# A change to a kernel

A Trainium2 kernel in raw Bass. Each change is traced through the code before it is run; then its result is given, and at the end why.

## The inputs

From the reference program:

~~~python
D_MODEL = 2048
BATCH = 1
SEQ = 256
DEPTH = 2
N_EVEN = (DEPTH + 1) // 2
N_ODD = DEPTH // 2
N_MEM = 256
ROPE_THETA = 500000.0
ROT_FRAC = 4
EPS = 1e-6
Q_BLOCK = 128
MLA_HEADS = 8
MLA_Q_RANK = 512
MLA_KV_RANK = 256
MLA_NOPE = 128
MLA_ROPE = 64
MLA_V = 128
MOBA_HEADS = 8
MOBA_DH = 128
MOBA_BLOCK = 256
MOBA_TOPK = 3
MOBA_QCHUNK = 32
SWA_HEADS = 16
SWA_KV_HEADS = 2
SWA_DH = 64
SWA_WINDOW = 128
DIL_HEADS = 6
DIL_DH = 128
DIL_PATTERNS = ((128, 1), (512, 4), (2048, 16))
MEM_HEADS = 4
MEM_DH = 128
MEMQ_W = MEM_HEADS * MEM_DH
EVEN_VW = MLA_HEADS * MLA_V + MOBA_HEADS * MOBA_DH + MEMQ_W
EVEN_SPLITS = (MLA_Q_RANK, MLA_KV_RANK, MLA_ROPE, 3 * MOBA_HEADS * MOBA_DH, MEMQ_W, EVEN_VW)
EVEN_IN = sum(EVEN_SPLITS)
ODD_VW = SWA_HEADS * SWA_DH + DIL_HEADS * DIL_DH + MEMQ_W
ODD_SPLITS = ((SWA_HEADS + 2 * SWA_KV_HEADS) * SWA_DH, 3 * DIL_HEADS * DIL_DH, MEMQ_W, ODD_VW)
ODD_IN = sum(ODD_SPLITS)
GRID_W = 64
CTX_LEN = 256
N_MIXERS = 2
N_LRU = (DEPTH + 1) // 2
def setup_inputs(seed=0):
    out = dict(first_inputs(seed))
    for name, value in second_inputs(seed + 1).items():
        if name != "x":
            out[name + "_2"] = value
    return out
def setup_inputs(seed=0):
    import zlib
    import numpy as np
    out = dict(_drawn_inputs(seed))
    spreads = {}
    factors = {'ev_norm_g': 8.0,
     'ev_q_norm_g': 8.0,
     'ev_kv_norm_g': 8.0,
     'ev_mem_norm_g': 8.0,
     'od_norm_g': 8.0,
     'od_sinks': 33.362,
     'od_mem_norm_g': 8.0,
     'final_norm_g': 2.807,
     'lru_conv_b_2': 3.117,
     'lru_gate_b_2': 25.695,
     'att_q_norm_2': 8.0,
     'att_k_norm_2': 8.0,
     'att_lambda_2': 6.981,
     'att_subln_2': 4.822}
    for name, (base, spread) in spreads.items():
        noise = np.random.default_rng([zlib.crc32(name.encode()), seed]).standard_normal(out[name].shape)
        drawn = base * np.exp(spread * noise) if base else spread * noise
        out[name] = __import__('jax').numpy.asarray(drawn.astype(out[name].dtype))
    for name, factor in factors.items():
        out[name] = (out[name] * factor).astype(out[name].dtype)
    return out
~~~

## The kernel

This version passes the check below. Parts that the changes do not touch are left out, as marked.

~~~python
import math
from contextlib import ExitStack
import numpy as np
import concourse.bass as bass
from concourse import mybir
F32 = mybir.dt.float32
F32R = mybir.dt.float32r
ACT = mybir.ActivationFunctionType
ALU = mybir.AluOpType
AX = mybir.AxisListType.X
P = 128
SEQ = 256
D = 2048
KT = D // P
TT = SEQ // P
EPS = 1e-6
# ... lines 17 to 44 left out
GROUPS = 4
LRU_C = 8.0
LAM_INIT = 0.8 - 0.6 * math.exp(-0.3 * 1)
CHUNK = 512
SLOTS = 4
# ... lines 50 to 58 left out
NCONST = _lay_consts()
NCONST_ALL = CONSTS["mla"][0]
# ... lines 61 to 108 left out
UNIT0 = {}
# ... lines 110 to 114 left out
    UNIT0[_name] = len(LO_BY)
# ... lines 116 to 120 left out
def multiplied(stage, c):
    return UNIT0[stage] + (c + 1) * CHUNK_UNITS[stage]
CHUNK0 = {"mkv0": 0, "mkv1": 2, "ev_a": 4, "ev_b": 6, "uq": 18, "ukv": 21, "od_b": 25, "od_c": 37}
RES0 = {"ev_out": 0, "od_out": 4, "lru_out": 8, "att_out": 12}
class Heads:
    def __init__(self, name, n0, turns, kind, q, k, v, gate, y0, mask, scale, mod_layer, mod_chunk0, mod0, mem=None, sink=None):
# ... lines 127 to 130 left out
        self.mem, self.sink = mem, sink
# ... lines 132 to 147 left out
def build(nc, t, consts, out):
    ctx = ExitStack()
    with ctx:
# ... lines 151 to 154 left out
        PS = ctx.enter_context(nc.psum_tensor("ps", [P, 8, CHUNK], F32))
        X = sb("x_res", [P, TT, D])
        CST = sb("consts", [P, NCONST_ALL])
# ... lines 158 to 161 left out
        ST = sb("stats", [P, 9, 4])
        HS = sb("head_stats", [P, 2, 16])
        SC = sb("scalars", [P, 512])
# ... lines 165 to 179 left out
        BUF = sb("second_block", [P, 17536])
        FTH = sb("features_hi", [P, KT, 2 * SEQ], F32R)
        FTL = sb("features_lo", [P, KT, 2 * SEQ], F32R)
# ... lines 183 to 197 left out
        ident = const("ident")
# ... lines 199 to 202 left out
        MEMX = MEMB[:].rearrange("p (t d) -> p t d", t=TT)
# ... lines 204 to 212 left out
        QS = a_qs.rearrange("p (a t c) -> p a t c", a=2, t=TT)
        KS = a_ks.rearrange("p (a t c) -> p a t c", a=2, t=TT)
        QKT = a_qkt.rearrange("p (a c) -> p a c", a=2)
        QRT = a_qrt.rearrange("p (a c) -> p a c", a=2)
        S = a_s.rearrange("p (a t c) -> p a t c", a=2, t=TT)
        PT = a_pt.rearrange("p (a c) -> p a c", a=2)
        YS = a_ys.rearrange("p (a t c) -> p a t c", a=2, t=TT)
        ROT_A, ROT_B = a_s[:, 0:512], a_s[:, 512:1024]
        MODS_EV, MODS_OD = HB[:, TT * EV_W:TT * EV_W + CHUNK], a_qrt
        NM, LS, RL, ES, SN = (HS[:, :, j:j + 2] for j in (0, 2, 4, 6, 8))
        XN, CN, CX = (BUF[:, j * TT * D:(j + 1) * TT * D].rearrange("p (t d) -> p t d", t=TT) for j in range(3))
        FG = BUF[:, 12288:12288 + D]
        TMP_B = BUF[:, 14336:16384].rearrange("p (j c) -> p j c", j=4)
        YL = BUF[:, 0:KT * 2 * SEQ].rearrange("p (k s) -> p k s", s=2 * SEQ)
        l_xc, l_gw, l_ri, SG, l_hs, LAF, LWF = carve(BUF, 8192, (1024, 1024, 2048, 512, 1024, 1024, 1024))
        XC = l_xc.rearrange("p (b c s) -> p b c s", b=2, c=2)
        GW = l_gw.rearrange("p (b j d) -> p b j d", b=2, j=4)
# ... lines 230 to 234 left out
        LTAB = SC[:, 164:164 + 18 * 12].rearrange("p (k j) -> p k j", j=12)
# ... lines 236 to 241 stand in the diff
        def DIAG(j):
            first = (16384 if j < 8 else D) + (j % 2) * 512
            return BUF[:, first:first + 512].rearrange("p (k d) -> p k d", k=4)
        d_qk, d_v, d_g, d_y, d_qkt, d_e, d_pt, d_os = carve(BUF, 0, (3072, 2048, 1024, 4096, 3072, 2048, 1024, 1024))
        RQK = d_qk.rearrange("p (t c) -> p t c", t=6)
        RV = d_v.rearrange("p (t c) -> p t c", t=4)
        RG = d_g.rearrange("p (t c) -> p t c", t=2)
        DYT = d_y.rearrange("p (k s) -> p k s", s=SEQ)
        DQK = d_qkt.rearrange("p (h c) -> p h c", h=4)
        DE = d_e.rearrange("p (a c s) -> p a c s", a=2, c=2)
        DPT = d_pt.rearrange("p (a c) -> p a c", a=2)
        OS = d_os.rearrange("p (t c) -> p t c", t=TT)
# ... lines 254 to 256 left out
        DYH, DYL = FTH[:, :, 0:SEQ], FTL[:, :, 0:SEQ]
        s_const, s_consta, s_rows, s_mem, s_x, s_bc, s_ctx, s_fg, s_cx2, s_out = map(sem, (
            "const_loaded", "first_const_loaded", "vector_rows_loaded", "mem_loaded", "x_loaded", "bcast_loaded",
            "ctx_loaded", "final_g_loaded", "ctx_loaded_again", "out_stored"))
# ... lines 261 to 267 stand in the diff
        s_stg, s_t1, s_qk, s_sc, s_sm, s_mx, s_ex, s_pt, s_pe, s_o, s_rl, s_ys, s_yt, s_yh, s_ye = map(sem, (
# ... lines 269 to 271 left out
        s_sk, s_sk2, s_l2 = map(sem, ("sink_shifted", "sink_max", "sink_added"))
# ... lines 273 to 279 stand in the diff
            "lru_ix", "lru_b", "lru_scan", "lru_sum", "lru_y", "lru_block_vectors"))
        s_yhi, s_ylo = map(sem, ("y_hi", "y_lo"))
        s_dg, s_gb, s_gbe = map(sem, ("gate_diag", "gate_bcast", "gate_bcast_ready"))
        s_dqe, s_dstep, s_tstep, s_pstep, s_dm, s_dp0, s_qn = map(sem, (
            "diff_chunk_evicted", "diff_head_step", "diff_tail_step", "diff_prep_step", "diff_qk_ms", "diff_qk_root", "diff_qk_normal"))
        s_e1, s_e2, s_e3, s_e4, s_e5, s_e8, s_e9, s_e10, s_e11, s_oe = map(sem, (
            "diff_qk_transposed", "diff_qk_ready", "diff_scores", "diff_max", "diff_exp", "diff_weights",
            "diff_w_transposed", "diff_w_ready", "diff_o", "diff_o_ready"))
        s_om, s_or, s_oy, s_dyt, s_dye = map(sem, ("diff_o_ms", "diff_o_root", "diff_y", "diff_y_transposed", "diff_y_ready"))
# ... lines 289 to 294 stand in the diff
        def lo_made(U, i=None, per=0, turns=0):
            pool, before = LO_BY[U]
            stage0 = max(u0 for u0 in UNIT0.values() if u0 <= U)
            a_turn = sum(LO_BY[u][0] == pool for u in range(stage0, stage0 + per))
            return s_lop if pool else s_lo, at(before + 1 - turns * a_turn, i, a_turn)
# ... lines 300 to 305 stand in the diff
                    src = t[name] if layer is None else t[name][layer]
                    while len(src.shape) > 1:
                        src = src.rearrange("a b -> (a b)") if len(src.shape) == 2 else src.rearrange("a b c -> (a b) c") \
# ... lines 309 to 316 stand in the diff
                if U + per >= SLOTS:
# ... lines 318 to 328 stand in the diff
                    for u in range(KT // 2):
# ... lines 330 to 337 stand in the diff
                unit(UNIT0["ev_a"] + 8 + u, t["ev_w_in"][0], 2 * u, 2, EV_CKV, EV_LAT - EV_CKV)
            chunk_loop("ev_b", t["ev_w_in"][0], EV_LAT, EV_W // CHUNK)
# ... lines 340 to 353 left out
            def lru_units(i):
                loop = i is not None
                for b in range(2):
                    n = sp.snap(i * 2 + b) if loop else b
                    for part in range(2):
                        for half in range(2):
                            U = UNIT0["lru_in"] + b * 4 + part * 2 + half
# ... lines 361 to 372 left out
            def att_units(i=None):
                for j in range(4):
                    for u in range(8):
                        unit(UNIT0["att_in"] + j * 8 + u, t["att_w_in_2"][0], u * 2, 2, j * D if i is None else i * CHUNK + j * D,
                             CHUNK, i, 32)
# ... lines 378 to 384 stand in the diff
                sp.dma_start(ov[:, :, c * CHUNK:(c + 1) * CHUNK], X[:, :, c * CHUNK:(c + 1) * CHUNK]).then_inc(s_out, 16)
            sp.wait_ge(s_out, 64)
        @block.tensor
        def _(pe):
            def split_ready(U, i=None, per=0):
                pe.wait_ge(*lo_made(U, i, per))
            def multiply(U, k0, nk, kt, n, tiles, x, i=None, per=0, hold=None):
                split_ready(U, i, per)
                wh, wl = (W[:, U % SLOTS, 0:nk * n].rearrange("p (k n) -> p k n", k=nk) for W in (WH, WL))
                for k in range(k0, k0 + nk):
                    for m, bank in tiles:
                        if hold is not None and k == k0 and m == hold[0]:
                            pe.wait_ge(*hold[1])
                        xh, xl = x(k, m)
                        for j, (a, w) in enumerate(((xh, wh), (xh, wl), (xl, wh))):
                            mm = pe.matmul(PS[:, bank, 0:n], a, w[:, k - k0, :], start=(k == 0 and j == 0), stop=(k == kt - 1 and j == 2))
                mm.then_inc(s_wused, 1)
            def product(stage, c, kt, n, tiles, x, i=None, per=0):
                units = -(-kt // 2)
                for u in range(units):
                    multiply(UNIT0[stage] + c * units + u, 2 * u, min(2, kt - 2 * u), kt, n, tiles, x, i, per)
# ... lines 406 to 419 left out
            def to_features(rows, first=0, count=8, before=None):
                for j in range(first, first + count):
                    q = fills[0]
                    if q >= 4:
                        pe.wait_ge(s_tmp, q - 3)
                    if before is not None:
                        before(j)
                    for k in range(2):
                        for tt in range(TT):
                            col = (k * TT + tt) * P
                            mm = pe.transpose(PS[:, 4 + q % 4, col:col + P], rows(tt, 2 * j + k), ident)
                    mm.then_inc(s_xt, 1)
                    fills[0] += 1
            def tiles_of(rows):
                return lambda tt, k: rows[:, tt, k * P:(k + 1) * P]
            def features_ready(ahead=0):
                pe.wait_ge(s_xl, fills[0] - ahead)
# ... lines 437 to 582 left out
            residual("od_out", OD_VW // P)
            pe.wait_ge(s_re, RES0["lru_out"])
            pe.wait_ge(s_xn, 1)
# ... lines 586 to 592 stand in the diff
                    pe.wait_ge(s_xc, n(1))
                    for part in range(2):
                        if part:
                            pe.wait_ge(s_gs, n(1))
# ... lines 597 to 602 stand in the diff
                                for j, (W, x) in enumerate(((WH, FTH), (WH, FTL), (WL, FTH))):
                                    mm = pe.matmul(PS[:, part * 2 + b, :], W[:, U % SLOTS, w], x[:, kk, :],
                                                   start=(kk == 0 and j == 0), stop=(kk == KT - 1 and j == 2))
                            mm.then_inc(s_wused, 1)
# ... lines 607 to 609 left out
                    for j in range(4):
                        mm = pe.matmul(PS[:, 4 + j, :], GW[:, b, j, :], XC[:, b, :, :].rearrange("p c s -> p (c s)"),
                                       start=True, stop=True)
                    mm.then_inc(s_gt, 1)
            def gate_row(j, bank, held):
                if held:
                    pe.wait_ge(s_gbe, held)
                pe.wait_ge(s_dg, j + 1)
# ... lines 618 to 645 stand in the diff
            def att_unit(i, u):
                part, v = divmod(u, 8)
                hold = None
                if part == 0:
                    tiles = [(2, 0), (3, 1)]
# ... lines 651 to 688 left out
            def weights_transposes(i, s):
# ... lines 690 to 692 left out
                for kt in range(4):
                    mm = pe.transpose(PS[:, 6, kt * P:(kt + 1) * P], DE[:, s % 2, 0, kt * P:(kt + 1) * P], ident)
                mm.then_inc(s_e9, 1)
            def weights_values(i, s):
                pe.wait_ge(s_e10, i * 8 + (s + 1))
                if s >= 1:
                    pe.wait_ge(s_oe, i * 8 + s)
                j = s // 2
                for kt in range(4):
# ... lines 702 to 726 stand in the diff
                scores(i, 0)
                for s in range(8):
                    att_unit(i, 2 * s)
# ... lines 730 to 732 left out
                    att_unit(i, 2 * s + 1)
                    weights_values(i, s)
# ... lines 735 to 765 stand in the diff
            act.dma_start(QG, t["att_q_norm_2"][0].unsqueeze(0).to_broadcast([P, 64])).then_inc(s_bc, 16)
# ... lines 767 to 769 left out
            def hi(U, n=UNIT, i=None, per=0):
                act.wait_ge(s_w[U % SLOTS], landed(U, i, per))
# ... lines 772 to 774 left out
            def his(stage, units, n=UNIT, i=None, per=0):
                for u in units:
                    hi(UNIT0[stage] + u, n, i, per)
            def squares(r, rows, junk):
                for j, row in enumerate(rows):
# ... lines 780 to 785 stand in the diff
            fills = [0]
            def scale_features(scale, shift, tmp, first=0, count=8):
                for j in range(first, first + count):
                    q = fills[0]
                    fills[0] += 1
                    act.wait_ge(s_xt, q + 1)
                    if q >= 4:
                        act.wait_ge(s_xl, q - 3)
                    for k in range(2):
                        ins = act.activation(tmp[:, q % 4, k * SEQ:(k + 1) * SEQ], PS[:, 4 + q % 4, k * SEQ:(k + 1) * SEQ], ACT.Identity,
                                             scale=scale(2 * j + k), bias=0.0 if shift is None else shift(2 * j + k))
                    ins.then_inc(s_tmp, 1)
# ... lines 798 to 838 left out
            def token_tiles(rows):
                return [rows[:, tt, :] for tt in range(TT)]
# ... lines 841 to 941 left out
            act.dma_start(CX, t["ctx_2"].rearrange("b (t p) d -> p (b t) d", p=P)).then_inc(s_ctx, 16)
            act.dma_start(FG, t["final_norm_g"].unsqueeze(0).to_broadcast([P, D])).then_inc(s_fg, 16)
            his("mod_last", range(4, 8))
            his("od_out", range(0, 13))
            act.wait_ge(s_ctx, 16)
# ... lines 947 to 967 stand in the diff
                act.wait_ge(s_y, n(2))
                for j in range(4):
                    act.activation(RI[:, j, :], PS[:, 4 + j, :], ACT.Sigmoid, bias=BV[:, b % 2, 5 + j:6 + j])
                act.activation(SG, PS[:, 2 + b % 2, :], ACT.Sigmoid).then_inc(s_sg, 1)
                act.wait_ge(s_sg, n(2))
# ... lines 973 to 975 left out
                    ins = act.activation(LW[:, d, :], RI[:, 2 * d, :], ACT.Tanh, scale=BV[:, b % 2, 9 + d:10 + d])
# ... lines 977 to 982 stand in the diff
                    for u in range(1, 4):
                        hi(ahead + u, UNIT, i, 8)
            with act.Fori(0, KT // 2 - 1) as i:
                for b in range(2):
# ... lines 987 to 1015 stand in the diff
                       None if isinstance(i, int) else i, 32)
            def take_chunk(i, part, dest, tiles, bank, silu=False):
                act.wait_ge(s_wused, i * 32 + (UNIT0["att_in"] + 32 + 8 * part + 8))
# ... lines 1019 to 1021 left out
            def exponentials(i, s):
                act.wait_ge(s_e4, i * 8 + (s + 1))
                for c in range(2):
                    ins = act.activation(DE[:, s % 2, c, :], PS[:, 4 + c, :], ACT.Exp, bias=NM[:, s % 2, c:c + 1],
                                         accum_out=LS[:, s % 2, c:c + 1])
                ins.then_inc(s_e5, 1)
            def weights_out(i, s):
                act.wait_ge(s_e9, i * 8 + (s + 1))
                act.copy(DPT[:, s % 2, :], PS[:, 6, :]).then_inc(s_e10, 1)
# ... lines 1031 to 1041 stand in the diff
                act.copy(DQK[:, j, 0:CHUNK], PS[:, 2, :])
                act.copy(DQK[:, j, CHUNK:CHUNK + SEQ], PS[:, 3, 0:SEQ]).then_inc(s_e2, 1)
            def projections_behind(i, heads):
# ... lines 1045 to 1048 left out
                att_hi(i, [21, 22, 23])
                act.wait_ge(s_dm, i + 2)
# ... lines 1051 to 1064 stand in the diff
            with act.Fori(0, GROUPS - 1) as i:
# ... lines 1066 to 1073 left out
                        take_chunk(i, 0, RQK[:, 4:6, :], 2, 0)
# ... lines 1075 to 1096 stand in the diff
        def _(dve):
            steps = [0]
            def link(ins):
                steps[0] += 1
                ins.then_inc(s_dve, 1)
                dve.wait_ge(s_dve, steps[0])
# ... lines 1103 to 1106 left out
            def los(stage, units, n=UNIT, i=None, per=0):
                for u in units:
                    lo(UNIT0[stage] + u, n, i, per)
            def mean_square(r, widths):
                dve.wait_ge(s_sq, SQUARED[r])
                first = 0
                for n, width in widths:
# ... lines 1114 to 1119 stand in the diff
            fills = [0]
            def split_features(dest_hi, dest_lo, tmp, first=0, count=8):
                for j in range(first, first + count):
                    q = fills[0]
                    fills[0] += 1
                    dve.wait_ge(s_tmp, q + 1)
                    src, h = tmp[:, q % 4, :], dest_hi(j)
                    if len(h.shape) == 3:
                        src = src.rearrange("p (k s) -> p k s", k=2)
                    dve.tensor_copy(h, src).then_inc(s_xh, 1)
                    dve.wait_ge(s_xh, q + 1)
                    dve.tensor_tensor(out=dest_lo(j), in0=src, in1=h.bitcast(F32), op=ALU.subtract).then_inc(s_xl, 1)
# ... lines 1132 to 1348 left out
            def normalized(dest, rows, r):
                dve.wait_ge(s_rs, r + 1)
                for tt in range(TT):
                    ins = dve.tensor_scalar(dest[:, tt, :], rows[:, tt, :], ST[:, r, tt:tt + 1], None, ALU.mult)
                ins.then_inc(s_xn, 1)
# ... lines 1354 to 1360 left out
            normalized(CN, CX, 4)
            los("od_out", range(22, 31))
# ... lines 1363 to 1376 stand in the diff
            rstd(6, 2)
            normalized(XN, X, 6)
# ... lines 1379 to 1398 left out
            def recur(n):
# ... lines 1400 to 1411 left out
                dve.tensor_tensor(out=HSC[:, 0, :], in0=HSC[:, 0, :], in1=HSC[:, 1, :], op=ALU.add).then_inc(s_hsum, 1)
# ... lines 1413 to 1418 stand in the diff
                dve.sem_inc(s, n)
# ... lines 1420 to 1426 left out
            conv(block_n(KT - 1), 1)
# ... lines 1428 to 1449 stand in the diff
                    ins = dve.tensor_tensor(out=scratch[:, m * CHUNK:(m + 1) * CHUNK], in0=PS[:, bank + m, :], in1=gates[m][:, cols], op=ALU.mult)
                ins.then_inc(s_rh, 1)
                dve.wait_ge(s_rh, q + 1 - RES0["lru_out"])
                for m in range(len(tiles)):
# ... lines 1454 to 1482 stand in the diff
                done = [0]
                def link(ins):
                    done[0] += 1
                    ins.then_inc(s, 1)
                    dve.wait_ge(s, i * per + done[0])
                return link, done
            def att_lo(i, units):
                for u in units:
                    lo(UNIT0["att_in"] + 32 + u if not isinstance(i, int) else UNIT0["att_in"] + 32 * (i + 1) + u, UNIT,
                       None if isinstance(i, int) else i, 32)
# ... lines 1493 to 1547 left out
            def projections_behind(i, heads):
# ... lines 1549 to 1568 left out
                att_lo(i, [27])
# ... lines 1570 to 1576 stand in the diff
                maxima(i, 0)
# ... lines 1578 to 1587 left out
            last = GROUPS - 1
# ... lines 1589 to 1621 stand in the diff
            def stage_heads(h):
# ... lines 1623 to 1697 left out
    consts = nc.dram_tensor("shape_constants", (P, NCONST), F32, kind="ExternalInput").ap()
# ... lines 1699 to 1701 left out
~~~

## The check

Each version is built for the chip and then run in the instruction-level simulator with its race detector on. The run must end, and the outputs must be finite and agree with the reference within bounds. A version can fail by a data race, a semaphore race, a deadlock, NaN or inf, wrong values, a read of memory that it has not written, or a refusal by the build. The simulator fills memory that was never written with NaN and refuses most reads of bytes that still belong to an earlier tile.

## Change 1, to the kernel above

~~~diff
--- before.py
+++ after.py
@@ -236,6 +236,7 @@
         BV = SC[:, 380:404].rearrange("p (b j) -> p b j", b=2)
         NSINK = SC[:, 404:436].rearrange("p (h t) -> p h t", t=TT)
         NLAM = SC[:, 436:437]
+        SQX, SQL, SQC = (SC[:, j:j + 8].rearrange("p (t c) -> p t c", t=TT) for j in (72, 56, 64))
         MSC = SC[:, 440:504]
         G_LAT, G_CTX, G_ATT = BUF[:, 12288:14336], BUF[:, 14336:16384], BUF[:, 0:D]
         ONES = BUF[:, 17408:17536]
@@ -261,7 +262,7 @@
         s_w = [sem(f"weights_landed{j}") for j in range(SLOTS)]
         s_hi, s_lo, s_lop, s_wused = map(sem, ("weights_hi", "weights_lo_by_vector", "weights_lo_by_gpsimd", "weight_units_used"))
         s_vt, s_vec, s_cond, s_cs = map(sem, ("vectors_transposed", "vectors_ready", "cond_hi", "cond_ready"))
-        s_sq, s_ms, s_rt, s_rs = map(sem, ("squares_summed", "mean_square", "root_taken", "rstd_ready"))
+        s_sq, s_sqc, s_ms, s_rt, s_rs = map(sem, ("squares_summed", "chunk_squares_summed", "mean_square", "root_taken", "rstd_ready"))
         s_xn, s_xt, s_tmp, s_xh, s_xl = map(sem, ("rows_normalized", "rows_transposed", "features_scaled", "features_hi", "features_lo"))
         s_ge, s_rh, s_re = map(sem, ("chunk_evicted", "residual_gated", "residual_added"))
         s_rope, s_kpe, s_kpt = map(sem, ("rope_done", "kpe_transposed", "kpe_ready"))
@@ -273,7 +274,7 @@
         s_mods, s_modt, s_modb, s_modd, s_msc = map(sem, ("mod_rows_ready", "mod_transposed", "mod_biased", "mod_ready", "mod_scale_ready"))
         s_dve = sem("vector_step")
         s_lam, s_exl, s_ltab, s_xf = map(sem, ("lru_decay_ready", "lru_exp_ready", "lru_table_ready", "x_final"))
-        SQUARED = np.cumsum([2, 2, 4, 2, 2, 2, 2, 2, 2]).tolist()
+        SQUARED = np.cumsum([2, 2, 4, 2, 2, 0, 2]).tolist()
         s_gw = [sem(f"gate_weights_landed{b}") for b in range(2)]
         s_cv, s_xc, s_gt, s_sg, s_gs, s_ab, s_w2a, s_w2, s_sqr, s_ix, s_b, s_sn, s_hsum, s_y, s_bv = map(sem, (
             "lru_conv_tap", "lru_conv", "lru_gates", "lru_sigmoids", "lru_silu", "lru_a", "lru_a2", "lru_1ma2", "lru_sqrt",
@@ -289,6 +290,10 @@
         N_CONST_BC = 5
         S_ROWS = 16 * sum(len(tile) for tile in VECTORS)
         OUT_AHEAD = 6
+        OUT_UNITS = ([(c, u) for c in range(2) for u in range(OUT_AHEAD)] + [(c, u) for c in range(2) for u in range(OUT_AHEAD, 8)]
+                     + [(c, u) for c in range(2, 4) for u in range(8)])
+        OUT_DONE = [max(j for j, unit in enumerate(OUT_UNITS) if unit[0] == c) + 1 for c in range(4)]
+        OUT_FILL = ((0, 1), (2,), (3, 4), (5,), (6, 7), (8,), (9, 10), (11,))
         block = ctx.enter_context(nc.Block())
         def landed(U, i=None, per=0):
             return at(16 * (U // SLOTS + 1), i, 16 * per // SLOTS)
@@ -300,6 +305,7 @@
         @block.sync
         def _(sp):
             sp.dma_start(CST[:], consts[:, 0:NCONST_ALL]).then_inc(s_const, 16)
+            sp.dma_start(MEMX, t["mem"].rearrange("b (t p) d -> p (b t) d", p=P)).then_inc(s_mem, 16)
             for v, tile in enumerate(VECTORS):
                 row = 0
                 for name, layer, n in tile:
@@ -309,8 +315,6 @@
                             if len(src.shape) == 3 else src.rearrange("a b c d -> (a b) c d")
                     sp.dma_start(GR[row:row + n, v, :], src.rearrange("(r c) -> r c", c=P)).then_inc(s_rows, 16)
                     row += n
-            sp.dma_start(MEMX, t["mem"].rearrange("b (t p) d -> p (b t) d", p=P)).then_inc(s_mem, 16)
-            sp.dma_start(X[:], t["x"].rearrange("b (t p) d -> p (b t) d", p=P)).then_inc(s_x, 16)
             def unit(U, w, k0, nk, col, n, i=None, per=0):
                 dst = RA[:, U % SLOTS, 0:nk * n].rearrange("p (k n) -> p k n", k=nk)
                 cols = col if i is None else sp.snap(col)
@@ -318,11 +322,13 @@
                     sp.wait_ge(*lo_made(U + per - SLOTS, i, per, 1 if per else 0))
                 src = w.rearrange("(k p) n -> p k n", p=P)[:, k0:k0 + nk, bass.ds(cols, n)]
                 sp.dma_start(dst, src).then_inc(s_w[U % SLOTS], 16)
-            def chunks(stage, w, col0, count, n=CHUNK, kt=KT):
+            def chunks(stage, w, col0, count, n=CHUNK, kt=KT, behind=None):
                 per = -(-kt // 2)
                 for c in range(count):
                     for u in range(per):
                         unit(UNIT0[stage] + c * per + u, w, u * 2, min(2, kt - u * 2), col0 + c * CHUNK, n)
+                        if behind is not None and c * per + u == SLOTS - 1:
+                            behind()
             def chunk_loop(stage, w, col0, count):
                 chunks(stage, w, col0, 1)
                 with sp.Fori(1, count) as i:
@@ -330,8 +336,10 @@
                         unit(UNIT0[stage] + u, w, u * 2, 2, i * CHUNK + col0, CHUNK, i, KT // 2)
             def mod_loop(h):
                 chunk_loop("mod_" + h.name, t["mod_w_2"][h.mod_layer], h.mod_chunk0 * CHUNK, h.turns)
-            sp.dma_start(CSTA[:], consts[:, NCONST_ALL:NCONST]).then_inc(s_consta, 16)
-            chunks("mkv0", t["ev_w_mem_kv"][0], 0, 2)
+            def rest_of_inputs():
+                sp.dma_start(X[:], t["x"].rearrange("b (t p) d -> p (b t) d", p=P)).then_inc(s_x, 16)
+                sp.dma_start(CSTA[:], consts[:, NCONST_ALL:NCONST]).then_inc(s_consta, 16)
+            chunks("mkv0", t["ev_w_mem_kv"][0], 0, 2, behind=rest_of_inputs)
             chunks("mkv1", t["od_w_mem_kv"][0], 0, 2)
             chunks("ev_a", t["ev_w_in"][0], 0, 1)
             for u in range(8):
@@ -378,7 +386,11 @@
             att_units()
             with sp.Fori(1, GROUPS) as i:
                 att_units(i)
-            chunk_loop("att_out", t["att_w_out_2"][0], 0, 4)
+            for j, (c, u) in enumerate(OUT_UNITS[:16]):
+                unit(UNIT0["att_out"] + j, t["att_w_out_2"][0], u * 2, 2, c * CHUNK, CHUNK)
+            with sp.Fori(2, 4) as i:
+                for u in range(8):
+                    unit(UNIT0["att_out"] + u, t["att_w_out_2"][0], u * 2, 2, i * CHUNK, CHUNK, i, 8)
             ov = out.rearrange("b (t p) d -> p (b t) d", p=P)
             for c in range(4):
                 sp.wait_ge(s_re, RES0["att_out"] + c + 1)
@@ -586,7 +598,6 @@
             to_features(tiles_of(CN))
             pe.wait_ge(s_xn, 2)
             to_features(tiles_of(XN))
-            features_ready()
             with pe.Fori(0, KT // 2) as i:
                 for b in range(2):
                     n = lambda plus: i * 2 + (b + plus)
@@ -597,6 +608,7 @@
                         for half in range(2):
                             U = UNIT0["lru_in"] + b * 4 + part * 2 + half
                             split_ready(U, i, 8)
+                            features_ready(0 if half else 4)
                             for k in range(8):
                                 w = slice(k * P, (k + 1) * P)
                                 kk = half * 8 + k
@@ -618,28 +630,24 @@
                 for k in range(4):
                     mm = pe.matmul(PS[:, bank, k * P:(k + 1) * P], ONES, DIAG(j)[:, k, :], start=True, stop=True)
                 mm.then_inc(s_gb, 1)
-            pe.wait_ge(s_y, KT + 2)
-            for j in range(8):
-                gate_row(j, 4 + j % 4, j - 3 if j >= 4 else 0)
             def ft(k, m):
                 return FTH[:, k, m * P:(m + 1) * P], FTL[:, k, m * P:(m + 1) * P]
             def lru_y(k, m):
                 if m == 0:
                     pe.wait_ge(s_ylo, k + 1)
                 return ft(k, m)
-            all_tiles = lambda b0: [(m, b0 + m) for m in range(4)]
+            all_tiles = lambda c: [(m, 4 * ((c + 1) % 2) + m) for m in range(4)]
+            pe.wait_ge(s_sg, KT + 1)
             product("lru_out", 0, KT, CHUNK, all_tiles(0), lru_y)
+            pe.wait_ge(s_gs, KT + 2)
+            for j in range(8):
+                gate_row(j, j % 4, j - 3 if j >= 4 else 0)
             pe.wait_ge(s_gbe, 8)
-            product("lru_out", 1, KT, CHUNK, all_tiles(4), ft)
+            product("lru_out", 1, KT, CHUNK, all_tiles(1), ft)
             for c in range(2, 4):
                 pe.wait_ge(s_re, RES0["lru_out"] + c - 1)
-                product("lru_out", c, KT, CHUNK, all_tiles(4 * (c % 2)), ft)
+                product("lru_out", c, KT, CHUNK, all_tiles(c), ft)
             pe.wait_ge(s_re, RES0["att_out"])
-            pe.wait_ge(s_xn, 3)
-            to_features(tiles_of(CN))
-            pe.wait_ge(s_xn, 4)
-            to_features(tiles_of(XN))
-            features_ready()
             def wait(s, value):
                 if not isinstance(value, int) or value > 0:
                     pe.wait_ge(s, value)
@@ -702,25 +710,38 @@
                     mm = pe.matmul(PS[:, 7, 0:P], DPT[:, s % 2, kt * P:(kt + 1) * P], RV[:, kt, j * P:(j + 1) * P],
                                    start=(kt == 0), stop=(kt == 3))
                 mm.then_inc(s_e11, 1)
-            def y_transposes(i):
+            def y_transposes(i, bank):
                 pe.wait_ge(s_oy, i + 1)
                 for j in range(4):
                     for tt in range(TT):
                         col = (j % 2 * TT + tt) * P
-                        mm = pe.transpose(PS[:, 2 + j // 2, col:col + P], OS[:, tt, j * P:(j + 1) * P], ident)
+                        mm = pe.transpose(PS[:, bank + j // 2, col:col + P], OS[:, tt, j * P:(j + 1) * P], ident)
                 mm.then_inc(s_dyt, 1)
             def projections_behind(i, heads):
                 for u in range(16, 24):
                     att_unit(i, u)
                 if heads:
                     pe.wait_ge(s_dqe, i * 4 + 6)
-                    y_transposes(i)
+                    y_transposes(i, 2)
                 for u in range(24, 28):
                     att_unit(i, u)
                 for j in range(4):
                     att_unit(i, 28 + j)
                     qk_transposes(i, j)
-            for u in range(16):
+            pe.wait_ge(s_xn, 3)
+            to_features(tiles_of(XN), 0, 4)
+            lat = fills[0] - 4
+            for u in range(8):
+                if u < 4:
+                    to_features(tiles_of(XN), 4 + u, 1)
+                pe.wait_ge(s_xl, lat + u + 1)
+                att_unit(-1, u)
+                if u == 4:
+                    pe.wait_ge(s_xn, 4)
+                if u >= 4:
+                    to_features(tiles_of(CN), 2 * (u - 4), 2)
+            features_ready()
+            for u in range(8, 16):
                 att_unit(-1, u)
             projections_behind(-1, False)
             with pe.Fori(0, GROUPS - 1) as i:
@@ -735,31 +756,32 @@
                 projections_behind(i, True)
             def att_y(k, m):
                 return DYH[:, k, m * P:(m + 1) * P], DYL[:, k, m * P:(m + 1) * P]
-            def out_unit(c, u):
+            def out_unit(j):
+                c, u = OUT_UNITS[j]
                 if c == 0:
                     pe.wait_ge(s_ylo, KT + 2 * u + 2)
-                multiply(UNIT0["att_out"] + 8 * c + u, 2 * u, 2, KT, CHUNK, [(m, 2 * (c % 2) + m) for m in range(TT)], att_y)
+                multiply(UNIT0["att_out"] + j, 2 * u, 2, KT, CHUNK, [(m, 2 * (c % 2) + m) for m in range(TT)], att_y)
             last = GROUPS - 1
             scores(last, 0)
             pe.wait_ge(s_dqe, 4 * GROUPS)
+            pe.wait_ge(s_e2, 4 * GROUPS)
             for s in range(8):
-                if s < OUT_AHEAD:
-                    out_unit(0, s)
-                if s == 4:
-                    pe.wait_ge(s_e2, 4 * GROUPS)
-                if s >= 4:
-                    gate_row(8 + s - 4, 2 + s % 2, 8 + s - 5 if s >= 6 else 0)
+                out_unit(OUT_FILL[s][0])
                 weights_transposes(last, s)
                 if s < 7:
                     scores(last, s + 1)
+                for j in OUT_FILL[s][1:]:
+                    out_unit(j)
                 weights_values(last, s)
-            pe.wait_ge(s_gbe, 12)
-            y_transposes(last)
-            for c in range(4):
-                if c >= 2:
+            for j in range(8, 12):
+                gate_row(j, 4 + j % 2, j - 1 if j >= 10 else 0)
+            pe.wait_ge(s_oe, 8 * GROUPS)
+            y_transposes(last, 6)
+            for j in range(2 * OUT_AHEAD, len(OUT_UNITS)):
+                c, u = OUT_UNITS[j]
+                if c >= 2 and u == 0:
                     pe.wait_ge(s_re, RES0["att_out"] + c - 1)
-                for u in range(OUT_AHEAD if c == 0 else 0, 8):
-                    out_unit(c, u)
+                out_unit(j)
         @block.scalar
         def _(act):
             act.dma_start(SUBG, t["att_subln_2"][0].unsqueeze(0).to_broadcast([P, 128])).then_inc(s_bc, 16)
@@ -780,6 +802,13 @@
                     if SQUARED[r] - len(rows) + j:
                         act.wait_ge(s_sq, SQUARED[r] - len(rows) + j)
                     act.activation(junk[:, 0:row.shape[-1]], row, ACT.Square, accum_out=ST[:, r, j:j + 1]).then_inc(s_sq, 1)
+            sums = [0]
+            def chunk_squares(tiles, sums_of, c, junk):
+                for tt in range(TT):
+                    if sums[0]:
+                        act.wait_ge(s_sqc, sums[0])
+                    act.activation(junk, tiles[:, tt, c * CHUNK:(c + 1) * CHUNK], ACT.Square, accum_out=sums_of[:, tt, c:c + 1]).then_inc(s_sqc, 1)
+                    sums[0] += 1
             def root(r, n):
                 act.wait_ge(s_ms, r + 1)
                 act.activation(ST[:, r, 0:n], ST[:, r, 0:n], ACT.Sqrt).then_inc(s_rt, 1)
@@ -947,21 +976,32 @@
             squares(4, token_tiles(CX), BUF[:, 0:D])
             his("od_out", range(13, 18))
             root(4, 2)
-            his("od_out", range(18, 36))
+            act.wait_ge(s_sq, SQUARED[4])
+            for c, units in enumerate((range(18, 22), range(22, 31), range(31, 36))):
+                his("od_out", units)
+                act.wait_ge(s_re, RES0["od_out"] + c + 1)
+                chunk_squares(X, SQX, c, BUF[:, 0:CHUNK])
             his("lru_in", range(0, 4))
             act.wait_ge(s_re, RES0["lru_out"])
-            squares(5, token_tiles(X), BUF[:, 0:D])
+            chunk_squares(X, SQX, 3, BUF[:, 0:CHUNK])
             root(5, 2)
             mod_scale = lambda j: (lambda k: MSC[:, 16 * j + k:16 * j + k + 1])
             mod_shift = lambda l, w: (lambda k: MODT[:, l, k, w:w + 1])
             act.wait_ge(s_msc, 4)
             scale_features(mod_scale(1), mod_shift(0, 1), TMP_B)
-            act.wait_ge(s_xf, 1)
-            squares(6, token_tiles(X), BUF[:, 0:D])
+            act.wait_ge(s_sqc, sums[0])
+            for tt in range(TT):
+                act.wait_ge(s_xf, tt + 1)
+                if tt:
+                    act.wait_ge(s_sq, SQUARED[6] - 1)
+                act.activation(BUF[:, 0:D], X[:, tt, :], ACT.Square, accum_out=ST[:, 6, tt:tt + 1]).then_inc(s_sq, 1)
             root(6, 2)
             scale_features(mod_scale(0), mod_shift(0, 0), TMP_B)
             his("lru_in", range(4, 8))
             act.sem_inc(s_sg, 1)
+            def y_hi(first, count, dest, src):
+                for k in range(first, first + count):
+                    act.copy(dest[:, k, :], src[:, k, :]).then_inc(s_yhi, 1)
             def lru_block(b, ahead, i=None):
                 n = lambda plus: b + plus if i is None else i * 2 + (b + plus)
                 act.wait_ge(s_gt, n(1))
@@ -977,6 +1017,8 @@
                 ins.then_inc(s_ab, 1)
                 if ahead is not None:
                     hi(ahead, UNIT, i, 8)
+                else:
+                    y_hi(0, 4, FTH, YL)
                 act.wait_ge(s_w2, n(1))
                 act.activation(LWF, LWF, ACT.Sqrt, scale=-1.0).then_inc(s_sqr, 1)
                 if ahead is not None:
@@ -987,29 +1029,31 @@
                     lru_block(b, UNIT0["lru_in"] + 8 + 4 * b, i)
             lru_block(KT - 2, UNIT0["lru_out"])
             lru_block(KT - 1, None)
-            def y_hi(first, count, dest, src):
-                for k in range(first, first + count):
-                    act.copy(dest[:, k, :], src[:, k, :]).then_inc(s_yhi, 1)
             def gate_rows_out(dest, j, bank):
                 act.wait_ge(s_gb, j + 1)
                 act.copy(dest[:, j % 4 * CHUNK:(j % 4 + 1) * CHUNK], PS[:, bank, :]).then_inc(s_gbe, 1)
+            y_hi(4, KT - 5, FTH, YL)
+            his("lru_out", range(4, 6))
             act.wait_ge(s_y, KT + 2)
+            y_hi(KT - 1, 1, FTH, YL)
             act.dma_start(CX, t["ctx_2"].rearrange("b (t p) d -> p (b t) d", p=P)).then_inc(s_cx2, 16)
+            his("lru_out", range(6, 12))
             for j in range(8):
-                y_hi(j, 1, FTH, YL)
-                gate_rows_out(G_LAT if j < 4 else G_CTX, j, 4 + j % 4)
-            y_hi(8, 8, FTH, YL)
-            his("lru_out", range(4, 8))
-            with act.Fori(1, 4) as i:
-                his("lru_out", range(8), i=i, per=8)
+                gate_rows_out(G_LAT if j < 4 else G_CTX, j, j % 4)
+            his("lru_out", range(12, 16))
+            def lru_squares(c):
+                act.wait_ge(s_re, RES0["lru_out"] + c + 1)
+                chunk_squares(X, SQL, c, BUF[:, 7680:8192])
+                chunk_squares(CX, SQC, c, BUF[:, 7680:8192])
+            for c in range(2, 4):
+                his("lru_out", range(8 * c, 8 * c + 8))
+                lru_squares(c - 2)
             his("att_in", range(0, 4))
-            act.wait_ge(s_re, RES0["att_out"])
-            squares(7, token_tiles(CX), BUF[:, 12288:12288 + D])
+            lru_squares(2)
+            lru_squares(3)
             root(7, 2)
-            squares(8, token_tiles(X), BUF[:, 12288:12288 + D])
+            scale_features(mod_scale(2), mod_shift(1, 0), TMP_B)
             root(8, 2)
-            scale_features(mod_scale(3), mod_shift(1, 1), TMP_B)
-            scale_features(mod_scale(2), mod_shift(1, 0), TMP_B)
             def att_hi(i, units):
                 for u in units:
                     hi(UNIT0["att_in"] + 32 + u if not isinstance(i, int) else UNIT0["att_in"] + 32 * (i + 1) + u, UNIT,
@@ -1031,11 +1075,11 @@
             def outputs_root(i):
                 act.wait_ge(s_om, i + 1)
                 act.activation(DS8, DS8, ACT.Sqrt).then_inc(s_or, 1)
-            def outputs_out(i):
+            def outputs_out(i, bank):
                 act.wait_ge(s_dyt, i + 1)
                 for j in range(2):
                     y = DYT[:, 4 * i + 2 * j:4 * i + 2 * j + 2, :] if isinstance(i, int) else DYT[:, bass.ds(i * 4 + 2 * j, 2), :]
-                    ins = act.copy(y, PS[:, 2 + j, :].rearrange("p (k s) -> p k s", k=2))
+                    ins = act.copy(y, PS[:, bank + j, :].rearrange("p (k s) -> p k s", k=2))
                 ins.then_inc(s_dye, 1)
             def qk_out(i, j):
                 act.wait_ge(s_e1, i * 4 + (j + 5))
@@ -1051,14 +1095,17 @@
                 act.activation(DS48, DS48, ACT.Sqrt).then_inc(s_dp0, 1)
                 att_hi(i, range(24, 28))
                 if heads:
-                    outputs_out(i)
+                    outputs_out(i, 2)
                 take_chunk(i, 2, RV, 4, 4)
                 att_hi(i, range(28, 32))
                 for j in range(4):
                     att_hi(i, [32 + j])
                     qk_out(i, j)
                 take_chunk(i, 3, RG, 2, 0, silu=True)
-            att_hi(-1, range(4, 12))
+            att_hi(-1, range(4, 8))
+            for j in range(4):
+                att_hi(-1, [8 + j])
+                scale_features(mod_scale(3), mod_shift(1, 1), TMP_B, 2 * j, 2)
             take_chunk(-1, 0, RQK[:, 4:6, :], 2, 0)
             att_hi(-1, range(12, 20))
             projections_behind(-1, False)
@@ -1075,22 +1122,23 @@
                 projections_behind(i, True)
             last = GROUPS - 1
             exponentials(last, 0)
-            y_hi(0, 2, DYH, DYT)
+            y_hi(0, 4, DYH, DYT)
             for s in range(8):
-                if s < OUT_AHEAD:
-                    his("att_out", [s + 4])
+                his("att_out", [OUT_FILL[s][0] + 4])
                 weights_out(last, s)
                 if s < 7:
                     exponentials(last, s + 1)
-                if s < OUT_AHEAD - 1:
-                    y_hi(2 * s + 2, 2, DYH, DYT)
-                if s >= 4:
-                    gate_rows_out(G_ATT, 8 + s - 4, 2 + s % 2)
+                his("att_out", [j + 4 for j in OUT_FILL[s][1:]])
+                if s < OUT_AHEAD - 2:
+                    y_hi(2 * s + 4, 2, DYH, DYT)
+            for j in range(8, 10):
+                gate_rows_out(G_ATT, j, 4 + j % 2)
             outputs_root(last)
-            outputs_out(last)
+            for j in range(10, 12):
+                gate_rows_out(G_ATT, j, 4 + j % 2)
+            outputs_out(last, 6)
             act.wait_ge(s_dye, GROUPS)
             y_hi(2 * OUT_AHEAD, KT - 2 * OUT_AHEAD, DYH, DYT)
-            his("att_out", range(OUT_AHEAD + 4, 16))
             with act.Fori(2, 4) as i:
                 his("att_out", range(8), i=i, per=8)
         @block.vector
@@ -1114,6 +1162,10 @@
                     ins = dve.tensor_scalar(ST[:, r, first:first + n], ST[:, r, first:first + n], 1.0 / width, EPS, ALU.mult, ALU.add)
                     first += n
                 ins.then_inc(s_ms, 1)
+            def mean_square_of_chunks(r, sums_of, summed):
+                dve.wait_ge(s_sqc, summed)
+                link(dve.tensor_reduce(ST[:, r, 0:TT], sums_of, AX, ALU.add))
+                dve.tensor_scalar(ST[:, r, 0:TT], ST[:, r, 0:TT], 1.0 / D, EPS, ALU.mult, ALU.add).then_inc(s_ms, 1)
             def rstd(r, n):
                 dve.wait_ge(s_rt, r + 1)
                 dve.reciprocal(ST[:, r, 0:n], ST[:, r, 0:n]).then_inc(s_rs, 1)
@@ -1363,14 +1415,14 @@
             residual_add("od_out", 2)
             los("od_out", range(31, 36))
             residual_add("od_out", 3)
-            mean_square(5, [(2, D)])
+            mean_square_of_chunks(5, SQX, 4 * TT)
             rstd(5, 2)
             dve.wait_ge(s_rs, 6)
             dve.wait_ge(s_fg, 16)
             for tt in range(TT):
                 ins = dve.scalar_tensor_tensor(out=X[:, tt, :], in0=X[:, tt, :], scalar=ST[:, 5, tt:tt + 1], in1=FG,
                                                op0=ALU.mult, op1=ALU.mult)
-            ins.then_inc(s_xf, 1)
+                ins.then_inc(s_xf, 1)
             part = lambda T, c: (lambda j: T[:, 2 * j:2 * j + 2, c * SEQ:(c + 1) * SEQ])
             split_features(part(FTH, 0), part(FTL, 0), TMP_B)
             mean_square(6, [(2, D)])
@@ -1413,6 +1465,11 @@
                 dve.wait_ge(s_hsum, n(1))
                 y = YL[:, n(0), :] if isinstance(n(0), int) else YL[:, bass.ds(n(0), 1), :].squeeze(1)
                 dve.tensor_tensor(out=y, in0=HSC[:, 0, :], in1=SG, op=ALU.mult).then_inc(s_y, 1)
+            def y_lo(first, count, dest_hi, dest_lo, src, base):
+                for k in range(first, first + count):
+                    dve.wait_ge(s_yhi, base + k + 1)
+                    dve.tensor_tensor(out=dest_lo[:, k, :], in0=src[:, k, :], in1=dest_hi[:, k, :].bitcast(F32),
+                                      op=ALU.subtract).then_inc(s_ylo, 1)
             def block_n(b, i=None):
                 return lambda plus: b + plus if i is None else i * 2 + (b + plus)
             for s, n in ((s_xc, 2), (s_gs, 2), (s_y, 2)):
@@ -1428,22 +1485,21 @@
             recur(block_n(KT - 2))
             los("lru_out", range(0, 4))
             decays(block_n(KT - 1), 1)
+            y_lo(0, 4, FTH, FTL, YL, 0)
             recur(block_n(KT - 1))
+            y_lo(4, KT - 5, FTH, FTL, YL, 0)
+            los("lru_out", range(4, 6))
+            y_lo(KT - 1, 1, FTH, FTL, YL, 0)
             def gate_diagonals(j, layer, w):
                 if j >= 2:
                     dve.wait_ge(s_gb, j - 1)
                 for k in range(4):
                     ins = dve.tensor_scalar(DIAG(j)[:, k, :], ident, MODT[:, layer, 2 * KT + 4 * (j % 4) + k, w:w + 1], None, ALU.mult)
                 ins.then_inc(s_dg, 1)
-            def y_lo(first, count, dest_hi, dest_lo, src, base):
-                for k in range(first, first + count):
-                    dve.wait_ge(s_yhi, base + k + 1)
-                    dve.tensor_tensor(out=dest_lo[:, k, :], in0=src[:, k, :], in1=dest_hi[:, k, :].bitcast(F32),
-                                      op=ALU.subtract).then_inc(s_ylo, 1)
-            def gated_residual(stage, c, tiles, gates, bank, rows, scratch):
+            def gated_residual(stage, c, used, tiles, gates, bank, rows, scratch):
                 cols = slice(c * CHUNK, (c + 1) * CHUNK)
                 q = RES0[stage] + c
-                dve.wait_ge(s_wused, multiplied(stage, c))
+                dve.wait_ge(s_wused, used)
                 dve.wait_ge(s_gbe, rows)
                 dve.wait_ge(s_re, q)
                 for m in range(len(tiles)):
@@ -1454,29 +1510,30 @@
                     x = tiles[m][:, cols]
                     ins = dve.tensor_tensor(out=x, in0=scratch[:, m * CHUNK:(m + 1) * CHUNK], in1=x, op=ALU.add)
                 ins.then_inc(s_re, 1)
-            for j in range(8):
+            def lru_residual(c):
+                gated_residual("lru_out", c, multiplied("lru_out", c), [CX[:, 0, :], CX[:, 1, :], X[:, 0, :], X[:, 1, :]], [G_CTX, G_CTX, G_LAT, G_LAT], 4 * ((c + 1) % 2),
+                               8, BUF[:, 0:2048])
+            for j in range(2):
+                gate_diagonals(j, 0, 0)
+            los("lru_out", range(6, 12))
+            for j in range(2, 8):
                 gate_diagonals(j, 0, j // 4)
-                y_lo(j, 1, FTH, FTL, YL, 0)
-            y_lo(8, 8, FTH, FTL, YL, 0)
             dve.wait_ge(s_cx2, 16)
-            def lru_residual(c):
-                gated_residual("lru_out", c, [CX[:, 0, :], CX[:, 1, :], X[:, 0, :], X[:, 1, :]], [G_CTX, G_CTX, G_LAT, G_LAT], 4 * (c % 2),
-                               8, BUF[:, 0:2048])
-            los("lru_out", range(4, 8))
-            for c in range(1, 4):
+            lru_residual(0)
+            los("lru_out", range(12, 16))
+            for c in range(2, 4):
                 los("lru_out", range(8 * c, 8 * c + 4))
                 lru_residual(c - 1)
                 los("lru_out", range(8 * c + 4, 8 * c + 8))
             los("att_in", range(0, 4))
             lru_residual(3)
-            mean_square(7, [(2, D)])
+            mean_square_of_chunks(7, SQL, 8 * TT + 3 * TT)
             rstd(7, 2)
-            normalized(CN, CX, 7)
-            mean_square(8, [(2, D)])
+            normalized(XN, X, 7)
+            mean_square_of_chunks(8, SQC, 12 * TT)
+            split_features(part(FTH, 1), part(FTL, 1), TMP_B)
             rstd(8, 2)
-            normalized(XN, X, 8)
-            split_features(part(FTH, 0), part(FTL, 0), TMP_B)
-            split_features(part(FTH, 1), part(FTL, 1), TMP_B)
+            normalized(CN, CX, 8)
             axial = const("axial").rearrange("p (t z a y f) -> p t z a y f", t=TT, z=2, a=2, y=2)
             PER_HEADS, PER_TAIL, PER_PREP = 8 * 3, 5, 12
             def linker(s, i, per):
@@ -1570,7 +1627,11 @@
                 qk_rotate(5, link)
                 assert done[0] == PER_PREP
                 att_lo(i, range(28, 36))
-            att_lo(-1, range(4, 20))
+            att_lo(-1, range(4, 8))
+            for j in range(4):
+                att_lo(-1, [8 + j])
+                split_features(part(FTH, 0), part(FTL, 0), TMP_B, 2 * j, 2)
+            att_lo(-1, range(12, 20))
             projections_behind(-1, False)
             with dve.Fori(0, GROUPS - 1) as i:
                 link, done = linker(s_dstep, i, PER_HEADS)
@@ -1589,33 +1650,36 @@
             link, done = linker(s_dstep, last, PER_HEADS)
             maxima(last, 0)
             combine(last, 0, link)
-            y_lo(0, 2, DYH, DYL, DYT, KT)
+            y_lo(0, 4, DYH, DYL, DYT, KT)
             for s in range(8):
-                if s < OUT_AHEAD:
-                    los("att_out", [s + 4])
+                los("att_out", [OUT_FILL[s][0] + 4])
                 if s < 7:
                     maxima(last, s + 1)
                     combine(last, s + 1, link)
-                if s < OUT_AHEAD - 1:
-                    y_lo(2 * s + 2, 2, DYH, DYL, DYT, KT)
+                los("att_out", [j + 4 for j in OUT_FILL[s][1:]])
+                if s < OUT_AHEAD - 2:
+                    y_lo(2 * s + 4, 2, DYH, DYL, DYT, KT)
                 output(last, s)
                 if s == 2:
                     dve.wait_ge(s_e2, 4 * GROUPS)
-                if 2 <= s < 6:
+                if s in (2, 3):
                     gate_diagonals(8 + s - 2, 1, 0)
             link, done = linker(s_tstep, last, PER_TAIL)
             outputs_square(last, link)
+            for j in range(10, 12):
+                gate_diagonals(j, 1, 0)
             outputs_gate(last, link)
             y_lo(2 * OUT_AHEAD, KT - 2 * OUT_AHEAD, DYH, DYL, DYT, KT)
             def att_residual(c):
-                gated_residual("att_out", c, [X[:, 0, :], X[:, 1, :]], [G_ATT, G_ATT], 2 * (c % 2), 12, BUF[:, 13312:14336])
-            los("att_out", range(OUT_AHEAD + 4, 12))
+                gated_residual("att_out", c, UNIT0["att_out"] + OUT_DONE[c], [X[:, 0, :], X[:, 1, :]], [G_ATT, G_ATT], 2 * (c % 2), 12,
+                               BUF[:, 13312:14336])
+            los("att_out", range(16, 18))
             att_residual(0)
-            los("att_out", range(12, 16))
-            for c in range(2, 4):
-                los("att_out", range(8 * c, 8 * c + 4))
-                att_residual(c - 1)
-                los("att_out", range(8 * c + 4, 8 * c + 8))
+            los("att_out", range(18, 20))
+            att_residual(1)
+            los("att_out", range(20, 28))
+            att_residual(2)
+            los("att_out", range(28, 32))
             att_residual(3)
         @block.gpsimd
         def _(pool):
~~~

### Trace

1. The hunks in order.
- Line 236: SQX, SQL, SQC views on SC[56:80].
- Semaphores: new `s_sqc`; SQUARED becomes [2,4,8,10,12,12,14].
- New OUT_UNITS, OUT_DONE, OUT_FILL.
- sync: `mem` first, X and CSTA behind unit 3 of `mkv0`; `att_out` loads in OUT_UNITS order (16 unrolled, then loop 2..3).
- tensor: `lru_in` feature waits split; `lru_out` c0 on banks 4-7, gate rows 0-7 on banks 0-3; the last block's transposes interleaved with att units; tail with `out_unit(j)`, rows 8-11 on banks 4/5, y transposes on 6/7.
- scalar: `chunk_squares` after each residual of `od_out` and `lru_out`; `y_hi` moved earlier; the tail driven by OUT_FILL.
- vector: the matching sums, splits, diagonals and residuals, and the same tail.

2. Inputs: does moving X and CSTA create a wait cycle? `unit` waits only if `U + per >= SLOTS`; unit 3 does not, and `behind()` runs when `c * per + u == SLOTS - 1`, so all three inputs are issued before the first wait. Closed.

3. Squares. `act.wait_ge(s_sq, SQUARED[4])` waits 12; the replaced block 6 makes 13 and 14, with `SQUARED[6] - 1` = 13 between them. `mean_square(6)` waits 14. The `s_sqc` counts are 8 (4*TT) for SQX, then 4 per lru chunk: SQL is complete at 8+14 = 22, which is `8 * TT + 3 * TT`, and SQC at 24 = `12 * TT`. Agrees. Whether SC[56:80] is free is decided by lines left out.

4. Waits of scalar on the od_out residuals: nine units a chunk; hi 18-21, then `s_re` 5; hi 22-30, then 6; hi 31-35, then 7. Vector prints `los("od_out", range(22, 31))`, residual 2, los 31-35, residual 3. Residuals 0 and 1 are not printed. The printed order has each hi ahead of the residual that needs it.

5. lru_out. Does `y_hi(0, 4, FTH, YL)` in the last block overwrite features still being read? The block opened with `s_gt`, which tensor raises after that block's input products, and matmuls complete in program order (the Trainium skill, TensorE). Closed. Bank use: c0 takes 4-7 after `s_sg` KT+1, which follows the sigmoids that read 4-7. Gate rows on 0-3 wait for `s_gs` KT+2. c1 on 0-3 waits for `s_gbe` 8. Yes, ordered. Units: hi 4-5 need units 0-1, whose rows 0-3 come from the earlier `y_hi`; hi 6-11 come after all sixteen rows. Closed.

6. Start of attention. `s_xn` 3 is now XN, and `split_features(part(FTH, 1)...)` fills columns 256-511, which tiles (2,0),(3,1) read. Unit u waits `lat + u + 1`; the transposes run one or more ahead. CN's transposes at u = 4..7 fill columns 0-255. Scalar's and vector's unit 8+j precedes two fills, and unit 8+j needs unit 4+j, which comes before those transposes' own waits. Closed.

7. Tail banks. Out units use 0-3. `qk_transposes` results leave banks 2 and 3 by `s_e2`, now waited for as `4 * GROUPS` = 16 before the loop. Rows 8 and 9 on banks 4 and 5 follow `weights_values(last, 7)`, after the exponentials of step 7. `y_transposes(last, 6)` is behind `s_oe` 8*GROUPS. No bank conflict is seen.

8. Tail order on units. `W[:, U % SLOTS, ...]` with SLOTS = 4 means the hi of unit j+4 lands in the WH slot that unit j reads. The scalar line `his("att_out", [OUT_FILL[s][0] + 4])` thus has to come after unit j is used. The body of `hi` past the landing wait is left out, but without a wait on `s_wused` for unit j the write would destroy weights still to be read.
Is every `out_unit(j)` able to run before the hi of j+4 is demanded? For c == 0 it waits `s_ylo, KT + 2 * u + 2`. Supply: `y_hi(0, 4)` before the loop, then `y_hi(2 * s + 4, 2)` at the end of scalar's step s for s < 4, after `his("att_out", [j + 4 for j in OUT_FILL[s][1:]])`.
- s=0: unit 0 needs 2 rows, unit 1 needs 4; both are among the first four. Hi 4 and hi 5 can run, then rows 4-5.
- s=1: unit 2 needs 6 rows: present. Hi 6, then rows 6-7 (eight rows).
- s=2: OUT_FILL[2] = (3, 4). Unit 3 needs 8: present, so hi 7 runs. Scalar goes through weights_out(2), exponentials(3), and reaches hi 8, the slot of unit 4.
Unit 4 is OUT_UNITS[4] = (0, 4) and waits `KT + 10`: ten rows. Only eight exist.

9. Can rows 8-9 come from elsewhere? `y_hi(2 * s + 4, 2)` at s = 2 is y_hi(8, 2), and it stands after `his("att_out", [8])` in scalar's in-order stream. Vector is in the same shape: `los("att_out", [j + 4 ...])` for unit 8 precedes `y_lo(8, 2, ...)`, which also needs `s_yhi` KT+9. No other printed line raises `s_ylo` to KT+10. LO_BY might give lo 8 to gpsimd, but scalar's hi 8 alone closes the cycle.
The ring: tensor at unit 4 waits for `s_ylo` = 26; that needs scalar's rows 8-9; scalar is held at hi 8 for unit 4's `s_wused`; unit 4 is on tensor. Later work cannot help, since all three streams are in program order.
Is KT the right base? The lru `y_lo` calls give 4 + 11 + 1 = 16 = KT. Yes.

10. What the former order did: one unit a step, unit s needing 2s+2 rows, with rows 2s+2 and 2s+3 made at the end of step s. Doubling units at s = 0 and s = 2 consumes six rows' lead by s = 2, while the head start grew by only two.

11. The remaining tail: diagonals 10 and 11 wait `s_gb` 9 and 10, and rows 8 and 9 are on tensor before that; rows 10 and 11 wait `s_gbe` 9 and 10. OUT_DONE = [14, 16, 24, 32] fits los 16-17, 18-19, 20-27, 28-31. No second cycle there.

12. Weighing. Step 9 is a cycle on every schedule once the last group's step s = 2 is reached; its only unprinted link is the slot wait in `hi`, which the four-slot WH demands. Steps 2 to 7 show no earlier race on the printed lines; SC[56:80] stays unseen. The forecast is a deadlock in the final attention group.

Verdict before the run: it deadlocks (chance of passing: 5 in 100).

### Result

The version deadlocked.

~~~text
DeadlockException: Deadlock detected!
simulate(): machine quiescent with 12 timeline(s) still parked — deadlock:
  Core 0: DVE waits for ACT, ACT waits for PE, PE waits for DVE.
  The program has branches, so an instruction said to be still to come may never run.
  Core 0: DVE is stuck at I-14996 (TensorTensor, kernel.py:1153): weights_hi (Sem114) is 758 and must be >= 759. ACT I-11820 (TensorCopy, kernel.py:796) would add 1, but ACT is stuck at it; 15 more instructions would add to it.
  Core 0: ACT is stuck at I-11820 (TensorCopy, kernel.py:796): weight_units_used (Sem117) is 754 and must be >= 755. PE I-8336 (Matmult, kernel.py:412) would add 1, but comes 12 instructions after I-8324, where PE is stuck; 27 more instructions would add to it.
  Core 0: PE is stuck at I-8324 (EventSemaphore, just befo
~~~

## Trying a fix

Steps 8 and 9 found it: `s_hi` 758 and `s_wused` 754 with 28 increments outstanding place PE at unit 4. The cut PE line likely waits on `s_ylo`. Unit 5 repeats the slip at s = 3, so both engines need a six-row lead, not merely reordering.

~~~diff
--- before.py
+++ after.py
@@ -1123,5 +1123,5 @@
             last = GROUPS - 1
             exponentials(last, 0)
-            y_hi(0, 4, DYH, DYT)
+            y_hi(0, 6, DYH, DYT)
             for s in range(8):
                 his("att_out", [OUT_FILL[s][0] + 4])
@@ -1130,6 +1130,6 @@
                     exponentials(last, s + 1)
                 his("att_out", [j + 4 for j in OUT_FILL[s][1:]])
-                if s < OUT_AHEAD - 2:
-                    y_hi(2 * s + 4, 2, DYH, DYT)
+                if s < OUT_AHEAD - 3:
+                    y_hi(2 * s + 6, 2, DYH, DYT)
             for j in range(8, 10):
                 gate_rows_out(G_ATT, j, 4 + j % 2)
@@ -1651,5 +1651,5 @@
             maxima(last, 0)
             combine(last, 0, link)
-            y_lo(0, 4, DYH, DYL, DYT, KT)
+            y_lo(0, 6, DYH, DYL, DYT, KT)
             for s in range(8):
                 los("att_out", [OUT_FILL[s][0] + 4])
@@ -1658,6 +1658,6 @@
                     combine(last, s + 1, link)
                 los("att_out", [j + 4 for j in OUT_FILL[s][1:]])
-                if s < OUT_AHEAD - 2:
-                    y_lo(2 * s + 4, 2, DYH, DYL, DYT, KT)
+                if s < OUT_AHEAD - 3:
+                    y_lo(2 * s + 6, 2, DYH, DYL, DYT, KT)
                 output(last, s)
                 if s == 2:
~~~

Rows now stand at 6, 8, 10 and 12 as steps 0 to 3 begin. Units 2, 3, 4 and 5 need 6, 8, 10 and 12, so neither hi 8 nor hi 9 closes a ring. Rows 0 to 11 belong to the three finished groups, and the total stays twelve, so `s_yhi` and `s_ylo` counts hold. Rows 8 to 11 are read earlier than before; their order after the scalar copies rests on left-out waits. The never-reached tail may hide a race. Chance of passing: 82 in 100.

The patched version passed the check.

The run confirms that the six-row lead cures the ring; order among rows 8 to 11 rested on left-out waits, and nothing was run on a chip. No run tested unit 5's slip alone. "need a six-row lead, not merely reordering" is false: a four-row lead with more rows per step would also do, and so would moving the two calls `y_hi(2 * s + 4, 2, ...)` and `y_lo(2 * s + 4, 2, ...)` to the head of their steps. That move gives the same order in scalar's stream as the patch, which is thus itself a reordering. The patch keeps `OUT_FILL` but puts two more rows ahead of both engines' step-0 work.

## Why change 1 failed

The deciding rule is in the code: no stream can pass its own unmet wait. Rows that a unit reads must therefore stand ahead of the reload of that unit's slot. The former loop kept this with one unit a step, whose rows were made before that step began. The Trainium skill's page on hangs lists unsatisfiable semaphore waits as a cause, so a chip would hang too (not run).

The trace in hindsight. The forecast was right, and by the real cause, in steps 8 and 9. Step 10 is false where it says the doubled steps consume "six rows' lead by s = 2". Two extra units, 1 and 4, take four rows: demand rises from six to ten, while supply rises from six to eight.

Step 8 inferred the slot wait in `hi` from left-out lines; the message confirms it, with ACT waiting on `weight_units_used`. Steps 3 and 4 left the use of SC[56:80] and od_out residuals 0 and 1 to unprinted lines; the patched version, which leaves both unaltered, settles them for the simulator. The trace stopped at unit 4 and did not carry the count on to unit 5.

To carry over. When a change makes a consumer take more units per loop step, recount per step the rows needed against the rows made, and carry the count past the first shortfall. Also check that each producer stream makes them before its own wait for the slot which that consumer frees.
